# A change to a kernel

A Trainium2 kernel in raw Bass. Each change is traced through the code before it is run; then its result is given, and at the end why.

## The inputs

From the reference program:

~~~python
D_MODEL = 1024
BATCH = 1
SEQ = 256
DEPTH = 4
HEAD_DIM = 64
ROT_DIM = HEAD_DIM // 4
ROPE_THETA = 500000.0
N_MIXERS = 3
A_HEADS = D_MODEL // HEAD_DIM
A_KV_HEADS = 4
A_WINDOW = 128
WIN_BLK = 128
B_HEADS = D_MODEL // HEAD_DIM
B_GROUPS = ((128, 1), (512, 4), (2048, 16))
C_HEADS = D_MODEL // HEAD_DIM
MOBA_BLOCK = 256
MOBA_TOPK = 3
MOBA_QCHUNK = 16
D_FF = ((8 * D_MODEL + 3 * 256 - 1) // (3 * 256)) * 256
DN_ALPHA = (2 * DEPTH) ** 0.25
DN_BETA = (8 * DEPTH) ** -0.25
LN_EPS = 1e-5
NEG = -1e30
DEPTH_2 = 2
MEM_TOKENS = 256
N_BRANCH = 4
BRANCH_DIM = 512
CONV_DIM = 512
CONV_WIDTH = 3
DSA_HEADS = 8
DSA_HEAD_DIM = 64
IDX_HEADS = 8
IDX_DIM = 64
TOPK_MAX = 256
Q_BLOCK = 128
HG_HEADS = 4
HG_DK = 128
HG_DV = 128
HG_CHUNK = 64
MEM_HEADS = 4
MEM_HEAD_DIM = 128
ROT_DIM_2 = DSA_HEAD_DIM // 4
FFN_DIM = ((8 * D_MODEL // 3 + 255) // 256) * 256
EPS = 1e-6
IN_COLS = sum(SPLIT_SIZES)
_drawn_inputs = setup_inputs
def setup_inputs(seed=0):
    out = dict(first_inputs(seed))
    for name, value in second_inputs(seed + 1).items():
        if name != "x":
            out[name + "_2"] = value
    return out
def setup_inputs(seed=0):
    import zlib
    import numpy as np
    out = dict(_drawn_inputs(seed))
    spreads = {}
    factors = {'a_b_qkv': 2.876,
     'a_sinks': 5.562,
     'dsa_q_norm_2': 8.0,
     'dsa_k_norm_2': 8.0,
     'hgrn_lower_bounds_2': 4.111,
     'hgrn_out_norm_2': 5.581,
     'mem_norm_2': 8.0,
     'mem_q_norm_2': 8.0,
     'mem_k_norm_2': 8.0,
     'norm_ffn_2': 2.752}
    for name, (base, spread) in spreads.items():
        noise = np.random.default_rng([zlib.crc32(name.encode()), seed]).standard_normal(out[name].shape)
        drawn = base * np.exp(spread * noise) if base else spread * noise
        out[name] = __import__('jax').numpy.asarray(drawn.astype(out[name].dtype))
    for name, factor in factors.items():
        out[name] = (out[name] * factor).astype(out[name].dtype)
    return out
~~~

## The kernel

This version passes the check below. Parts that the changes do not touch are left out, as marked.

~~~python
from contextlib import ExitStack
import concourse.bass as bass
from concourse import mybir
import numpy as np
F32 = mybir.dt.float32
F32R = mybir.dt.float32r
I32 = mybir.dt.int32
ALU = mybir.AluOpType
ACT = mybir.ActivationFunctionType
AX = mybir.AxisListType
P = 128
SEQ, D = 256, 1024
T = SEQ // P
KC = D // P
NW = 512
# ... lines 16 to 18 left out
SLOTS = 3
HD, ROT = 64, 16
HALF = ROT // 2
# ... lines 22 to 29 stand in the diff
TOPK = min(256, SEQ // 4)
GRP = 8
HG, HGD, HGC = 4, 128, 64
# ... lines 33 to 44 left out
    def did(self, ins):
        ins.then_inc(self.sem, 1)
        self.n += 1
    def settle(self, but=0):
        self.eng.wait_ge(self.sem, self.n - but)
def build(nc, x_in, positions, ln_g, ln_b, a_w_qkv, a_b_qkv, a_sinks, a_w_o, a_b_o, b_w_qkv, b_w_o, c_w_qkv, c_w_o,
# ... lines 51 to 53 left out
    with ctx:
        def sb(name, shape, dt=F32):
            return ctx.enter_context(nc.sbuf_tensor(name, shape, dt))
# ... lines 57 to 64 left out
        sinks = sb("sinks", [P, 2, 16])
# ... lines 66 to 74 left out
        sm = sb("sm", [P, 3, 768])
        pts = sb("pts", [P, 2, 768])
        masks = sb("masks", [P, 5, SEQ])
# ... lines 78 to 83 left out
        arena = sb("arena", [P, AREA])
        convw = sb("convw", [P, DEPTH2, 3, 4])
        lbp = sb("lbp", [P, 8, HG])
        small = sb("small", [P, 112])
# ... lines 88 to 97 stand in the diff
        dlo = nc.alloc_sbuf_tensor_at("dlo", [P, 2, 2, D], F32R, offset=dn_off)
        dhi_at = {(0, 0): dn_off + 16 * D, (0, 1): dn_off + 20 * D, (1, 0): dn_off + 24 * D, (1, 1): sm_at + 4 * D}
# ... lines 100 to 114 left out
        dist = blk(0, SEQ).bitcast(I32)
        dwork = blk(1, SEQ).bitcast(I32)
# ... lines 117 to 120 left out
        HSTATE = [blk(0)[:, 0:512], blk(0)[:, 512:1024], blk(2)[:, 0:512]]
# ... lines 122 to 127 left out
        banks = {n: ctx.enter_context(nc.psum_tensor(f"bank_{n}", [P, 512], F32))
                 for n in ("L0", "L1", "S0", "S1", "T0", "T1", "O0", "O1")}
        LB, SB, TB, OB = (["L0", "L1"], ["S0", "S1"], ["T0", "T1"], ["O0", "O1"])
        QB = SB + LB
        ACC = [["S0", "S1"], ["O0", "O1"]]
# ... lines 133 to 135 left out
        aev, dev = sem("act_evacuated"), sem("dve_evacuated")
# ... lines 137 to 143 left out
        turn_done = sem("turn_done")
        rope_done = sem("rope_done")
        s_done = sem("s_done")
        ttr_done, nb_done = sem("ttr_done"), sem("nb_done")
# ... lines 148 to 161 left out
        dve_step, act_step, pool_step = sem("dve_step"), sem("act_step"), sem("pool_step")
        stages = []
# ... lines 164 to 170 stand in the diff
            return st
        def load_gains(rows, after):
            add("gains", rows=rows, after=after)
            n["gb"] += len(rows)
        def split(src, ready, dst, nkc=KC, inside=False):
# ... lines 176 to 186 left out
        def renorm(norm, dst, alpha, lhs=None, weights=None, bias=False):
            st = add("renorm", norm=norm, dst=dst, alpha=alpha, lhs=lhs, bias=bias, w=n["w"], gbv=n["gb"],
                     rows=x if norm == "layer" else r, second=second[0] if lhs else None,
# ... lines 190 to 220 left out
        def pair(lhs, loads, evac, kws):
# ... lines 222 to 231 left out
            which = "aev" if evac == "act" else "dev"
            n[which] += 4
            return [((aev, dev)[evac != "act"], n[which] - 1 + q) for q in range(2)]
        def pair_end():
            st = [q for q in stages if q["kind"] == "pair"][-1]
# ... lines 237 to 244 stand in the diff
        def rope(buf, nh, table, after):
            add("rope", buf=buf, nh=nh, table=table, after=after)
            n["rope"] += 1
            return (rope_done, n["rope"])
        def headnorm(buf, nh, hd, gain, after, gate=None):
            add("headnorm", buf=buf, nh=nh, hd=hd, gain=gain, after=after, gate=gate)
# ... lines 251 to 258 stand in the diff
            for st in fill:
                st["kind"] = "fill"
            bank0 = 0
# ... lines 262 to 268 stand in the diff
                        if used + width > NW:
# ... lines 270 to 278 stand in the diff
                n["p"] += 1
                n["tp"] += len(u["turns"])
                u["pta0"], u["by_act"] = n["pta"], [shared and q > 0 for q in range(len(u["turns"]))]
                n["pta"] += sum(u["by_act"])
                n["pt"] += len(u["turns"]) - sum(u["by_act"])
                if in_twos:
                    seg = u["seg0"] if i % 2 == 0 else seg
                    u["segs"] = [seg + 2 * b + i % 2 + 1 for b in range(u["banks"])]
                else:
                    u["segs"] = [u["seg0"] + b + 1 for b in range(u["banks"])]
            n["unit"] += len(units)
            return (o_done, n["unit"])
# ... lines 291 to 328 left out
        def causal(i, t):
            return (masks[:, i, P:SEQ], P) if t == 0 else (masks[:, i, :], SEQ)
# ... lines 331 to 335 left out
        for i in range(DEPTH):
            kind, j = i % 3, i // 3
            if kind == 0:
                qT = blk(0, 2048).rearrange("p (h s) -> p h s", s=SEQ)
                kT = blk(2, 1024).rearrange("p (h s) -> p h s", s=SEQ)
# ... lines 341 to 349 left out
                tks = [next_tok(), next_tok()]
# ... lines 351 to 354 left out
                k_ok = rope(heads(tks[0]), 8, 0, is_in[0])
                pair_end()
                q_ok = rope(heads(tks[1]), 8, 0, is_in[1])
                turn(tks[0], k_ok, kT)
                add("exp_table")
                add("biased_rows", inn=n["inn"])
# ... lines 361 to 369 stand in the diff
                    for t in range(T):
                        m, nk = causal(1, t)
                        rows.append(([(m, [(head_ap(qT, h, t * P, t * P + P),
                                            kT[HD * (h % 2):HD * (h % 2) + HD, kv, 0:nk], nk)])],
# ... lines 374 to 380 stand in the diff
                kT = [blk(3 + g).rearrange("p (h s) -> p h s", s=SEQ) for g in range(3)]
                vv = [blk(6 + g).rearrange("p (t c) -> p t c", t=T) for g in range(3)]
                def b_cols(which, g, half):
                    c0 = (g * 3 + which) * D + half * NW
                    return [(0, cols(b_w_qkv[j], c0, c0 + NW))]
                for half in range(2):
                    pend, todo = [], [(w, g) for g in range(3) for w in range(2)] + [(2, g) for g in range(3)]
                    if half == 0:
                        dsts = [next_tok(), next_tok()]
                        is_in = pair(lhs, [b_cols(0, 0, 0), b_cols(1, 0, 0)], "act",
                                     [dict(dst=dsts[0], after=[]), dict(dst=dsts[1], after=[])])
# ... lines 392 to 399 stand in the diff
                        if (which, g) == (2, 2):
                            add("exp_table")
                        st = linear(lhs, b_cols(which, g, half), NW, "act", dst=dst, after=after)
                        done = (aev, n["aev"])
                        if which < 2:
# ... lines 405 to 411 stand in the diff
                            hh = half * 8 + h
                            k0, nk = (P, P) if t == 0 else (0, SEQ)
                            prod = [(head_ap(qT[g], h, t * P, t * P + P), head_ap(kT[g], h, 0, nk), nk) for g in range(3)]
                            pieces = [(masks[:, 2:5, P:SEQ], prod)] if t == 0 else \
                                [(masks[:, 2:4, :], prod[0:2]), (masks[:, 4, :], prod[2:3])]
# ... lines 417 to 423 stand in the diff
                kT = blk(2, 2048).rearrange("p (h s) -> p h s", s=SEQ)
                vv = blk(4, 2048).rearrange("p (t c) -> p t c", t=T)
                def c_cols(c):
                    return [(0, cols(c_w_qkv[j], c * NW, (c + 1) * NW))]
                dsts = [next_tok(), next_tok()]
                is_in = pair(lhs, [c_cols(0), c_cols(1)], "act", [dict(dst=dsts[0], after=[]), dict(dst=dsts[1], after=[])])
# ... lines 430 to 437 stand in the diff
                    if c == 5:
                        add("exp_table")
                    st = linear(lhs, c_cols(c), NW, "act", dst=dst, after=[])
                    done = (aev, n["aev"])
                    if which < 2:
# ... lines 443 to 449 stand in the diff
                    for t in range(T):
                        m, nk = causal(0, t)
                        rows.append(([(m, [(head_ap(qT, h, t * P, t * P + P), head_ap(kT, h, 0, nk), nk)])],
# ... lines 453 to 459 stand in the diff
            if i == 1:
                add("bound_logs")
            lhs = renorm("layer", r, ALPHA, lhs, wo, bias)
            x_is = (x_ready, n["xr"])
# ... lines 464 to 473 left out
        ps2 = smflat[:, 0:3 * 512].rearrange("p (a b) -> p a b", a=3)
        def heads_of(buf, d):
            return buf.rearrange("p t (h d) -> p t h d", d=d)
        for l in range(DEPTH2):
# ... lines 478 to 482 left out
            mqT = blk(2).rearrange("p (h s) -> p h s", s=SEQ)
# ... lines 484 to 509 left out
            k_ok = headnorm(heads_of(ta, 128), 4, 128, gains[:, l, 384:512], k_in)
# ... lines 511 to 514 left out
            small_ok = (aev, n["aev"])
# ... lines 516 to 525 left out
            q_ok = headnorm(heads_of(tc, 128), 4, 128, gains[:, l, 256:384], is_in[1])
            gate_1 = gate(3, 1, ta)
            gate_st = stages[-1]
            gate_st["kind"] = "fill"
# ... lines 530 to 536 stand in the diff
            units = []
            for h in range(4):
                units.append(dict(dv=128, sink=None, rows=[
# ... lines 540 to 546 stand in the diff
            n["sel"] += T
            lift(3, ylhs, 1, gate_1, first=True)
            gate_0 = gate(1, 0, tb)
            headnorm(heads_of(tc, HD), 8, HD, gains[:, l, 0:64], dq_in)
# ... lines 551 to 557 stand in the diff
            conv_in = (aev, n["aev"])
            units = []
            for h in range(8):
                rows = []
                for t in range(T):
                    nk = P * (t + 1)
                    rows.append(([(sel[:, t, 0:nk], [(head_ap(dqT, h, t * P, t * P + P),
# ... lines 565 to 571 stand in the diff
            add("conv", l=l, after=conv_in)
            gate_00 = gate(0, 0, tc, inside=yb_split)
# ... lines 574 to 631 left out
        full, count = [], [0] * SLOTS
# ... lines 633 to 793 left out
        def _(act):
# ... lines 795 to 840 left out
            for st in stages:
# ... lines 842 to 850 left out
                elif st["kind"] == "bound_logs":
# ... lines 852 to 856 left out
                    act.activation(lbp[:, 5, :], lbp[:, 4, :], ACT.Ln, bias=1.0).then_inc(trig, 1)
# ... lines 858 to 898 left out
                elif st["kind"] == "turn":
                    for t in range(T):
# ... lines 901 to 921 stand in the diff
                        for q, (c0, c1) in enumerate(u["turns"]):
                            if u["by_act"][q]:
# ... lines 924 to 930 stand in the diff
                        act.wait_ge(rl_done, k + 1)
                        act.wait_ge(pv_done, k + 1)
                        for row, (_, _, o) in enumerate(u["rows"]):
                            ins = act.activation(o, banks[OB[k % 2]][:, row * u["dv"]:(row + 1) * u["dv"]], ACT.Copy,
                                                 scale=rl[:, k % 4, row:row + 1])
# ... lines 936 to 952 left out
                elif st["kind"] == "ffn":
                    w0, d0 = st["w"], st["d"]
                    then, mem_split = st["then"], st["mem_split"]
                    def hi_down(j):
# ... lines 957 to 960 left out
                        for k in range(2):
                            act.activation(dhi[d % 2, k][:, :], draw[:, d % 2, k, :], ACT.Copy).then_inc(dhi_done, 1)
# ... lines 963 to 1063 left out
        def _(dve):
# ... lines 1065 to 1113 left out
                    dve.tensor_tensor_reduce(out=smflat[:, 0:D], in0=st["dst"][:, t, :], in1=st["dst"][:, t, :], scale=1.0,
                                             scalar=0.0, op0=ALU.mult, op1=ALU.add,
                                             accum_out=vst[:, t:t + 1]).then_inc(var_done, 1)
# ... lines 1117 to 1120 left out
                    step.did(dve.scalar_tensor_tensor(out=x[:, t, :], in0=st["dst"][:, t, :], scalar=mv[:, t, 0:1],
                                                      in1=gb[:, 0, :], op0=ALU.subtract, op1=ALU.mult))
# ... lines 1123 to 1131 left out
                    dve.scalar_tensor_tensor(out=r[:, t, :], in0=st["dst"][:, t, :], scalar=rs[:, t:t + 1],
                                             in1=gb[:, 0, :], op0=ALU.mult, op1=ALU.mult).then_inc(x_ready, 1)
# ... lines 1134 to 1151 left out
                    dve.tensor_tensor(st["tk"][:, t, :], ps[:, :], abias[:, c0:c0 + NW], ALU.add).then_inc(dev, 1)
# ... lines 1153 to 1167 left out
            def lifted(w, t, half, bank, held, first=False):
                gate, gate_is = held
                h0 = half * NW
                dve.wait_ge(aev, gate_is)
                dve.wait_ge(lin_done, lin_at[w, t])
                if first:
                    dve.tensor_tensor(r[:, t, h0:h0 + NW], gate[:, t, :], banks[bank][:, :], ALU.mult).then_inc(dev, 1)
                else:
                    step.did(dve.tensor_tensor(gate[:, t, :], gate[:, t, :], banks[bank][:, :], ALU.mult))
                    step.settle()
                    dve.tensor_tensor(r[:, t, h0:h0 + NW], r[:, t, h0:h0 + NW], gate[:, t, :], ALU.add).then_inc(dev, 1)
            for st in stages:
                at = st["at"]
                if st["kind"] == "setup":
# ... lines 1182 to 1198 left out
                    src = ang
                    for part in PI_PARTS:
# ... lines 1201 to 1203 left out
                        src = r_
# ... lines 1205 to 1215 left out
                    for dst, a in ((rope_s, r_), (rope_c, c_)):
                        ins = dve.tensor_scalar(dst[:, :, :, :].rearrange("p b t c -> p (b t c)"), a, PI_IN, -PI_IN,
                                                ALU.min, ALU.max)
                        if dst is rope_s:
                            step.did(ins)
                    ins.then_inc(trig, 1)
# ... lines 1222 to 1238 stand in the diff
                    dve.tensor_tensor(lbp[:, 2, :], lbp[:, 1, :], lbp[:, 0, :], ALU.subtract).then_inc(trig, 1)
                    dve.wait_ge(trig, 5)
                    step.did(dve.scalar_tensor_tensor(out=lbp[:, 6, :], in0=lbp[:, 2, :], scalar=0.0, in1=lbp[:, 5, :],
                                                      op0=ALU.min, op1=ALU.subtract))
# ... lines 1243 to 1281 left out
                elif st["kind"] == "biased_rows":
                    dve.wait_ge(rows_full, 16 * st["inn"])
# ... lines 1284 to 1335 left out
                elif st["kind"] == "dup":
                    dve.wait_ge(rope_done, at["rope"])
                    dve.tensor_copy(st["buf"][:, :, :, HD:2 * HD], st["buf"][:, :, :, 0:HD]).then_inc(rope_done, 1)
                elif st["kind"] == "headnorm":
                    nh, hd = st["nh"], st["hd"]
                    dve.wait_ge(*st["after"])
                    dve.wait_ge(x_ready, at["xr"])
# ... lines 1343 to 1360 left out
                elif st["kind"] == "norms":
                    count = at["stat"]
                    if st["layer"]:
                        for t in range(T):
                            dve.wait_ge(dev, at["dev"] - 2 + 2 * t)
# ... lines 1366 to 1370 left out
                        for t in range(T):
                            dve.wait_ge(var_done, count + t + 1)
# ... lines 1373 to 1375 left out
                        for t in range(T):
                            dve.wait_ge(rstd_done, count + t + 1)
# ... lines 1378 to 1381 left out
                    dve.wait_ge(dev, at["dev"])
                    if at["xr"]:
                        dve.wait_ge(x_ready, at["xr"])
                    for t in range(T):
                        dve.tensor_tensor_reduce(out=blk(5 + t), in0=x[:, t, :], in1=x[:, t, :], scale=1.0, scalar=0.0,
                                                 op0=ALU.mult, op1=ALU.add, accum_out=vst[:, t:t + 1]).then_inc(var_done, 1)
                    for t in range(T):
                        dve.wait_ge(rstd_done, count + t + 1)
                        dve.scalar_tensor_tensor(out=r[:, t, :], in0=x[:, t, :], scalar=rs[:, t:t + 1], in1=mix_gain,
                                                 op0=ALU.mult, op1=ALU.mult).then_inc(x_ready, 1)
                elif st["kind"] == "attention":
                    U = st["units"]
                    if at["sel"]:
                        dve.wait_ge(sel_done, at["sel"])
# ... lines 1396 to 1417 stand in the diff
                            dve.wait_ge(pv_done, k - 1)
                        for q, (c0, c1) in enumerate(u["turns"]):
# ... lines 1420 to 1435 stand in the diff
                        if i < len(U):
                            maxima(i)
# ... lines 1438 to 1444 left out
                elif st["kind"] == "ffn":
                    w0, d0 = st["w"], st["d"]
                    then, mem_split = st["then"], st["mem_split"]
                    def lo_down(j):
                        d = d0 + j
                        for k in range(2):
                            dve.wait_ge(dhi_done, 2 * d + k + 1)
                            dve.tensor_tensor(dlo[:, d % 2, k, :], draw[:, d % 2, k, :], dhi[d % 2, k][:, :].bitcast(F32),
                                              ALU.subtract).then_inc(dlo_done, 1)
# ... lines 1454 to 1465 left out
                    def add_rows(t):
                        for h in range(2):
                            q = slice(h * NW, (h + 1) * NW)
                            dve.scalar_tensor_tensor(out=x[:, t, q], in0=x[:, t, q], scalar=st["alpha"],
                                                     in1=banks[ACC[t][h]][:, :], op0=ALU.mult, op1=ALU.add).then_inc(dev, 1)
# ... lines 1471 to 1582 left out
                elif st["kind"] == "decayed":
# ... lines 1584 to 1586 left out
                    dve.wait_ge(aev, st["aev_q"])
# ... lines 1588 to 1599 left out
                elif st["kind"] == "hgrn":
                    k = 1 if st["l"] > 0 else 0
                    ha, hd_, hp = st["counts"]
                    for t in range(T):
                        dve.wait_ge(hg_pe, hp + t + 1)
                        dve.tensor_tensor(tiled(5)[:, t, :].rearrange("p (h s) -> p h s", s=P),
                                          banks[SB[t]][:, :].rearrange("p (h s) -> p h s", s=P),
                                          chmask[:, :].unsqueeze(1).to_broadcast([P, HG, P]), ALU.mult).then_inc(hg_dve, 1)
# ... lines 1608 to 1622 left out
                elif st["kind"] == "select":
                    split_upto(st["fill"][0]["w"] + 1)
                    for t in range(T):
                        acc = score[t][:, 0, :]
                        for e in range(4):
                            k = at["rel"] + 4 * t + e
                            dve.wait_ge(rel_done, k + 1)
                            for q in range(2):
                                h = 2 * (2 * (e // 2) + q) + e % 2
                                rel, w = relu2[:, k % 2, q, 0:P * (t + 1)], iwb[:, t, h:h + 1]
# ... lines 1633 to 1638 left out
                                    step.did(ins)
                                    step.settle()
# ... lines 1641 to 1654 stand in the diff
                        dve.tensor_tensor(st["sel"][:, t, 0:P * (t + 1)], st["sel"][:, t, 0:P * (t + 1)], causal(0, t)[0],
                                          ALU.add).then_inc(sel_done, 1)
        @block.tensor
        def _(pe):
            held = {}
            def take(bank):
                if bank in held:
                    pe.wait_ge(*held.pop(bank))
            def turn_rows(st, t):
                pe.wait_ge(*st["when"][t])
                for g in range(2):
# ... lines 1666 to 1668 left out
                    for k in range(4):
                        c0 = (4 * g + k) * P
                        mm = pe.transpose(banks[name][:, k * P:(k + 1) * P], st["rows"][:, t, c0:c0 + P], ident[:, :])
                    mm.then_inc(tp_done, 1)
                    held[name] = (tlo_done, st["at"]["sg"] + 2 * t + g + 1)
            def turn_heads(st):
                at = st["at"]
                pe.wait_ge(*st["ready"])
                for t in range(T):
# ... lines 1678 to 1681 left out
                    mm.then_inc(tp_done, 1)
                    held[name] = (turn_done, at["turn"] + t + 1)
            def product(st, first=0, last=None):
# ... lines 1685 to 1689 left out
                for step_ in range(first, T * nkc if last is None else last):
# ... lines 1691 to 1698 left out
                    for b, kk in [divmod(2 * k, nkc), divmod(2 * k + 1, nkc)] if st["turned"] else [(0, k)]:
                        if t == 0 and b == 0 and kk % 2 == 0:
                            pe.wait_ge(ready, max(v[kk + 1] for v in values))
# ... lines 1702 to 1738 left out
            for st in stages:
# ... lines 1740 to 1802 left out
                elif st["kind"] == "attention":
                    U = st["units"]
                    pe.wait_ge(*st["first"])
                    def scores(i):
                        u, was = U[i], -1
                        for q, (row, off, width, bank, b0, m, products) in enumerate(u["pieces"]):
# ... lines 1809 to 1815 left out
                            if q + 1 == len(u["pieces"]) or u["pieces"][q + 1][3] != bank:
                                mm.then_inc(s_done, 1)
                                held[name] = (ttr_done, u["ttr0"] + q + 1)
                    def scores_of_two(i):
# ... lines 1820 to 1824 left out
                        for q, pieces in enumerate(zip(*(v["pieces"] for v in two))):
                            for e in range(len(pieces[0][6])):
                                for v, (row, off, width, bank, b0, m, products) in zip(two, pieces):
                                    qq, kk, nk = products[e]
                                    b1 = b0 + sum(c for _, _, c in products[:e])
                                    mm = pe.matmul(banks[name(v, bank)][:, b1:b1 + nk], qq, kk, start=True, stop=True)
                                    if e + 1 == len(products) and (q + 1 == len(v["pieces"]) or v["pieces"][q + 1][3] != bank):
                                        mm.then_inc(s_done, 1)
                                        held[name(v, bank)] = (ttr_done, v["ttr0"] + q + 1)
                    def turned(i):
                        u, k = U[i], at["unit"] + i
                        pe.wait_ge(p_done, k + 1)
                        for q, (c0, c1) in enumerate(u["turns"]):
                            name = TB[(u["tp0"] + q) % 2]
                            take(name)
                            for c in range(c0, c1, P):
                                mm = pe.transpose(banks[name][:, c - c0:c - c0 + P], st["ps"][:, k % 3, c:c + P], ident[:, :])
                            mm.then_inc(tp_done, 1)
                            held[name] = (pt_act_done, u["pta0"] + sum(u["by_act"][:q + 1])) if u["by_act"][q] else \
                                (pt_done, u["pt0"] + q + 1 - sum(u["by_act"][:q + 1]))
                    def values_(i):
# ... lines 1846 to 1848 left out
                        pe.wait_ge(pt_done, u["pt0"] + len(u["turns"]) - sum(u["by_act"]))
                        if any(u["by_act"]):
                            pe.wait_ge(pt_act_done, u["pta0"] + sum(u["by_act"]))
# ... lines 1852 to 1859 stand in the diff
                    for i in range(len(U) + 3):
                        if i == st["lead"]:
                            for late in st["behind"]:
# ... lines 1863 to 1875 left out
                elif st["kind"] == "ffn":
                    w0, d0, sg0, tp0, h0 = st["w"], st["d"], at["sg"], at["tp"], at["h"]
# ... lines 1878 to 1885 left out
                    def turned_hidden(j, t=None):
                        q = j + (t == 1)
                        name = TB[(tp0 + q) % 2]
                        pe.wait_ge(h_done, h0 + 1 + max(turn_of(j, t_) for t_ in ((0, 1) if t is None else (t,))))
# ... lines 1890 to 1894 left out
                        mm.then_inc(tp_done, 1)
                        held[name] = (tlo_done, sg0 + q + 1)
                    def down(j, t, ks=(0, 1)):
# ... lines 1898 to 1911 left out
                        if t == 1 and ks[-1] == 1:
                            mm.then_inc(down_done, 1)
                        elif j == FJ - 1 and t == 0:
                            mm.then_inc(sum_done, 1)
# ... lines 1916 to 2042 left out
~~~

## The check

Each version is built for the chip and then run in the instruction-level simulator with its race detector on. The run must end, and the outputs must be finite and agree with the reference within bounds. A version can fail by a data race, a semaphore race, a deadlock, NaN or inf, wrong values, a read of memory that it has not written, or a refusal by the build. The simulator fills memory that was never written with NaN and refuses most reads of bytes that still belong to an earlier tile. The race detector takes semaphore waits and drains, with what follows from them, as order. Queue order serves between TensorE's matmuls and transposes, except in the row-tile case below; on another engine it does not order a compute instruction's write after an earlier compute instruction's read, whatever the distance. It also counts as data races, when nothing orders them, two engines on one PSUM bank and 32-partition quadrant, reads included; two matmuls from different row tiles of one tiling mode into one bank and quadrant; and two Pool instructions in which different Q7 cores both read or both write the same 16 partitions, the cores being counted from each operand's start partition. A wait on an engine's compute instruction covers its earlier compute instructions. Most reads of SBUF or PSUM bytes last written under another tensor's name are refused, padding included.

## Change 1, to the kernel above

~~~diff
--- before.py
+++ after.py
@@ -22,8 +22,9 @@
 THETA = 500000.0
 DEPTH, DEPTH2 = 4, 2
 ALPHA = (2 * DEPTH) ** 0.25
-NEG = -1e30
+FAR = 1e30
 TAKEN = -3e38
+BY = -HD ** -0.5
 LN_EPS, RMS_EPS = 1e-5, 1e-6
 DILATIONS = (1, 4, 16)
 A_REACH, B_REACH = 127, 128
@@ -88,10 +89,10 @@
         vst, rs, mhalf = small[:, 0:16], small[:, 16:32], small[:, 32:48]
         mv = small[:, 48:52].rearrange("p (t s) -> p t s", s=2)
         mxs = small[:, 56:72].rearrange("p (u s) -> p u s", s=4)
-        mx1, nb, ls, rl, es = (small[:, q:q + 8].rearrange("p (u s) -> p u s", s=2) for q in range(72, 112, 8))
+        nb, ls, rl = (small[:, q:q + 8].rearrange("p (u s) -> p u s", s=2) for q in range(80, 104, 8))
         bns = sb("bns", [P, T, 2, 6])
         iwb = sb("iwb", [P, T, 8])
-        sk8 = sb("sk8", [P, 2, 16])
+        sk = sb("sk", [P, 2, 16])
         hdl = sb("hdl", [P, NCH * HG])
         m8 = sb("m8", [P, T, GRP])
         draw = nc.alloc_sbuf_tensor_at("draw", [P, 2, 2, D], F32, offset=dn_off)
@@ -164,7 +165,7 @@
         chunks = []
         lin_at, fin = {}, {}
         n = dict(lin=0, w=0, d=0, aev=0, dev=0, tp=0, sg=0, turn=0, rope=0, seg=0, unit=0, stat=0, ffn=0, gb=0,
-                 xr=0, h=0, ttr=0, p=0, pt=0, pta=0, rel=0, conv=0, hga=0, hgd=0, hgp=0, sel=0, inn=0)
+                 xr=0, h=0, ttr=0, p=0, pt=0, pta=0, nb=0, rel=0, conv=0, hga=0, hgd=0, hgp=0, sel=0, inn=0)
         def add(kind, **kw):
             st = dict(kind=kind, at=dict(n), deferred=False, **kw)
             stages.append(st)
@@ -237,8 +238,8 @@
             add("pair_end", of=st)
         def cols(w, c0, c1):
             return w[:, c0:c1].rearrange("(k p) n -> p k n", p=P)
-        def turn(src, ready, dst, nb_=4):
-            st = add("turn", src=src, ready=ready, dst=dst, nb=nb_)
+        def turn(src, ready, dst, nb_=4, by=1.0):
+            st = add("turn", src=src, ready=ready, dst=dst, nb=nb_, by=by)
             n["tp"] += T
             n["turn"] += T
             return st
@@ -251,8 +252,8 @@
             n["stat"] += 1
             n["rope"] += 1
             return (rope_done, n["rope"])
-        def attention(units, scale, ready, first, behind, lead=2, in_twos=False, fill=(), ps=sm, rounds=0, shared=False):
-            add("attention", units=units, scale=scale, ready=ready, first=first, behind=behind, lead=lead, in_twos=in_twos,
+        def attention(units, ready, first, behind, lead=2, in_twos=False, fill=(), ps=sm, rounds=0, shared=False):
+            add("attention", units=units, ready=ready, first=first, behind=behind, lead=lead, in_twos=in_twos,
                 fill=fill, ps=ps, qb=SB if fill else QB, rounds=rounds)
             for st in behind:
                 st["deferred"] = True
@@ -262,7 +263,8 @@
             for i, u in enumerate(units):
                 u["bank0"] = bank0
                 u["seg0"], u["ttr0"], u["p0"], u["tp0"], u["pt0"] = n["seg"], n["ttr"], n["p"], n["tp"], n["pt"]
-                u["pieces"], off, bank, used = [], 0, 0, 0
+                u["edge"] = edge = 1 if u["sink"] else 0
+                u["pieces"], off, bank, used = [], edge, 0, 0
                 for row, (pieces, _, _) in enumerate(u["rows"]):
                     for mask, products in pieces:
                         width = sum(c for _, _, c in products)
@@ -270,9 +272,11 @@
                             bank, used = bank + 1, 0
                         u["pieces"].append((row, off, width, bank, used, mask, products))
                         off, used = off + width, used + width
-                u["cols"], u["banks"] = off, bank + 1
+                u["banks"] = bank + 1
                 per_bank = 3 * P if off > NW else NW
-                u["turns"] = [(c, min(c + per_bank, off)) for c in range(0, off, per_bank)]
+                u["turns"] = [(c, min(c + per_bank, off)) for c in range(edge, off, per_bank)]
+                u["nb"] = n["nb"] + 1 if len(u["pieces"]) > len(u["rows"]) else None
+                n["nb"] += u["nb"] is not None
                 bank0 += u["banks"]
                 n["seg"] += u["banks"]
                 n["ttr"] += len(u["pieces"])
@@ -361,9 +365,9 @@
                 tk = next_tok()
                 linear(lhs, a_cols(1), NW, "bias", tk=tk, c=1, v=vv, inn=n["inn"])
                 ok = rope(heads(tk), 8, 0, (dev, n["dev"]))
-                turn(tks[1], q_ok, qT[:, 0:4])
+                turn(tks[1], q_ok, qT[:, 0:4], by=BY)
                 first = (turn_done, n["turn"])
-                behind = [turn(tk, ok, qT[:, 4:8])]
+                behind = [turn(tk, ok, qT[:, 4:8], by=BY)]
                 units = []
                 for h in range(16):
                     kv, rows = h // 4, []
@@ -374,7 +378,7 @@
                                      [vv[:, s, kv * HD:kv * HD + HD] for s in range(nk // P)],
                                      r[:, t, h * HD:h * HD + HD]))
                     units.append(dict(rows=rows, dv=HD, sink=(j, h)))
-                o_is = attention(units, HD ** -0.5, [(turn_done, n["turn"]), (dev, n["dev"])], first, behind, in_twos=True)
+                o_is = attention(units, [(turn_done, n["turn"]), (dev, n["dev"])], first, behind, in_twos=True)
                 wo, bias = a_w_o[j], True
             elif kind == 1:
                 qT = [blk(g).rearrange("p (h s) -> p h s", s=SEQ) for g in range(3)]
@@ -392,8 +396,8 @@
                         q_ok = rope(dsts[0].rearrange("p t (h d) -> p t h d", d=HD), 8, 0, is_in[0])
                         pair_end()
                         k_ok = rope(dsts[1].rearrange("p t (h d) -> p t h d", d=HD), 8, 0, is_in[1])
-                        turn(dsts[0], q_ok, qT[0])
-                        pend, todo = [(dsts[1], k_ok, kT[0])], todo[2:]
+                        turn(dsts[0], q_ok, qT[0], by=BY)
+                        pend, todo = [(dsts[1], k_ok, kT[0], 4, 1.0)], todo[2:]
                     for which, g in todo:
                         dst = vv[g] if which == 2 else next_tok()
                         after = [(o_done, n["unit"])] if which == 2 and n["unit"] else []
@@ -405,7 +409,7 @@
                             ok = rope(dst.rearrange("p t (h d) -> p t h d", d=HD), 8, 0, done)
                         for f in pend:
                             turn(*f)
-                        pend = [(dst, ok, (qT, kT)[which][g])] if which < 2 else []
+                        pend = [(dst, ok, (qT, kT)[which][g], 4, (BY, 1.0)[which])] if which < 2 else []
                     units = []
                     for pair_ in range(4):
                         for t, h in [(t, h) for t in range(T) for h in (2 * pair_, 2 * pair_ + 1)]:
@@ -417,7 +421,7 @@
                             rows = [(pieces, [vv[g][:, s, h * HD:h * HD + HD] for g in range(3) for s in range(nk // P)],
                                      r[:, t, hh * HD:hh * HD + HD])]
                             units.append(dict(rows=rows, dv=HD, sink=None))
-                    o_is = attention(units, HD ** -0.5, [(aev, n["aev"])], (turn_done, n["turn"]), [st], lead=1, in_twos=True, shared=True)
+                    o_is = attention(units, [(aev, n["aev"])], (turn_done, n["turn"]), [st], lead=1, in_twos=True, shared=True)
                 wo, bias = b_w_o[j], False
             else:
                 qT = blk(0, 2048).rearrange("p (h s) -> p h s", s=SEQ)
@@ -430,8 +434,8 @@
                 ok = rope(dsts[0].rearrange("p t (h d) -> p t h d", d=HD), 8, 0, is_in[0])
                 pair_end()
                 ok2 = rope(dsts[1].rearrange("p t (h d) -> p t h d", d=HD), 8, 0, is_in[1])
-                turn(dsts[0], ok, qT[:, 0:4])
-                pend = [(dsts[1], ok2, qT[:, 4:8])]
+                turn(dsts[0], ok, qT[:, 0:4], by=BY)
+                pend = [(dsts[1], ok2, qT[:, 4:8], 4, BY)]
                 for c in range(2, 6):
                     which, half = c // 2, c % 2
                     dst = vv[:, :, half * NW:(half + 1) * NW] if which == 2 else next_tok()
@@ -443,7 +447,7 @@
                         ok = rope(dst.rearrange("p t (h d) -> p t h d", d=HD), 8, 0, done)
                     for f in pend:
                         turn(*f)
-                    pend = [(dst, ok, (qT, kT)[which][:, 4 * half:4 * half + 4])] if which < 2 else []
+                    pend = [(dst, ok, (qT, kT)[which][:, 4 * half:4 * half + 4], 4, (BY, 1.0)[which])] if which < 2 else []
                 units = []
                 for h in range(16):
                     rows = []
@@ -453,7 +457,7 @@
                                      [vv[:, s, h * HD:h * HD + HD] for s in range(nk // P)],
                                      r[:, t, h * HD:h * HD + HD]))
                     units.append(dict(rows=rows, dv=HD, sink=None))
-                o_is = attention(units, HD ** -0.5, [(aev, n["aev"])], (turn_done, n["turn"]), [st], in_twos=True)
+                o_is = attention(units, [(aev, n["aev"])], (turn_done, n["turn"]), [st], in_twos=True)
                 wo, bias = c_w_o[j], False
             load_gains([ln_g[i, 0], ln_b[i, 0]], [o_is, (x_ready, n["xr"])])
             lhs = split(r, o_is, (xt_hi, xt_lo))
@@ -530,7 +534,7 @@
             add("select", iqT=iqT, kkT=kkT, sel=sel, ready=is_turned, fill=[gate_st])
             n["rel"] += 4 * T
             n["seg"] += 4 * T
-            turn(tc, q_ok, mqT)
+            turn(tc, q_ok, mqT, by=-128 ** -0.5)
             add("exp_table")
             st = linear(lhs, w_cols(C_DQ), NW, "act", dst=tc, after=[])
             dq_in = (aev, n["aev"])
@@ -540,7 +544,7 @@
                     ([(zeros[:, :], [(mqT[:, h, t * P:t * P + P], mkT[:, h, :], SEQ)])],
                      [mvv[:, s, h * 128:h * 128 + 128] for s in range(T)], ym[:, t, h * 128:h * 128 + 128])
                     for t in range(T)]))
-            o_is = attention(units, 128 ** -0.5, [], (turn_done, n["turn"]), [], fill=[st], ps=ps2, rounds=6)
+            o_is = attention(units, [], (turn_done, n["turn"]), [], fill=[st], ps=ps2, rounds=6)
             ylhs = split(ym, o_is, (yt_hi, yt_lo), nkc=4)
             lift(3, ylhs, 0, gate_0, first=True)
             add("topk", sel=sel, rounds=(6, TOPK // GRP))
@@ -551,7 +555,7 @@
             gate_1 = gate(1, 1, ta)
             q_ok = rope(heads_of(tc, HD), 8, 1, dq_in)
             linear(lhs, w_cols(C_AX), NW, "act", turned=True, dst=blk(0).rearrange("p (h s) -> p h s", s=SEQ), after=[])
-            turn(tc, q_ok, dqT)
+            turn(tc, q_ok, dqT, by=BY)
             add("exp_table")
             fill = [linear(lhs, w_cols(c0), NW, "act", turned=True, dst=blk(b_).rearrange("p (h s) -> p h s", s=SEQ), after=[])
                     for b_, c0 in ((1, C_AC), (2, C_AB))]
@@ -565,7 +569,7 @@
                                                       kkT[HD * (h % 2):HD * (h % 2) + HD, 0, 0:nk], nk)])],
                                  [dvv[:, s, :] for s in range(t + 1)], yb[:, t, h * HD:h * HD + HD]))
                 units.append(dict(rows=rows, dv=HD, sink=None))
-            o_is = attention(units, HD ** -0.5, [(aev, small_ok[1])], (turn_done, n["turn"]), [], in_twos=True, fill=fill,
+            o_is = attention(units, [(aev, small_ok[1])], (turn_done, n["turn"]), [], in_twos=True, fill=fill,
                              ps=ps2)
             ylhs = split(yb, o_is, (yt_hi, yt_lo), nkc=4, inside=True)
             yb_split = stages[-1]
@@ -901,21 +905,22 @@
                         act.wait_ge(tp_done, at["tp"] + t + 1)
                         act.activation(st["dst"][:, 0:st["nb"], t * P:t * P + P],
                                        banks[TB[(at["tp"] + t) % 2]][:, 0:st["nb"] * P].rearrange("p (h s) -> p h s", s=P),
-                                       ACT.Copy).then_inc(turn_done, 1)
+                                       ACT.Copy, scale=st["by"]).then_inc(turn_done, 1)
                 elif st["kind"] == "attention":
                     U = st["units"]
                     def exps(i):
                         u, k = U[i], at["unit"] + i
-                        act.wait_ge(nb_done, k + 1)
-                        if u["sink"]:
-                            j, h = u["sink"]
-                            step.did(act.activation(es[:, k % 4, 0:len(u["rows"])], nb[:, k % 4, 0:len(u["rows"])], ACT.Exp,
-                                                    bias=sinks[:, j, h:h + 1]))
+                        if u["nb"]:
+                            act.wait_ge(nb_done, u["nb"])
+                        else:
+                            act.wait_ge(ttr_done, u["ttr0"] + len(u["pieces"]))
                         for row in range(len(u["rows"])):
                             mine = [q for q in u["pieces"] if q[0] == row]
                             q = slice(mine[0][1], mine[-1][1] + mine[-1][2])
+                            if u["sink"]:
+                                q = slice(q.start - (row == 0), q.stop + (row > 0))
                             ins = act.activation(st["ps"][:, k % 3, q], st["ps"][:, k % 3, q], ACT.Exp, bias=nb[:, k % 4, row:row + 1],
-                                                 scale=st["scale"], accum_out=ls[:, k % 4, row:row + 1])
+                                                 scale=-1.0, accum_out=ls[:, k % 4, row:row + 1])
                         ins.then_inc(p_done, 1)
                     def copies(i):
                         u, k = U[i], at["unit"] + i
@@ -924,7 +929,7 @@
                                 if k >= 2:
                                     act.wait_ge(pv_done, k - 1)
                                 act.wait_ge(tp_done, u["tp0"] + q + 1)
-                                act.activation(pts[:, k % 2, c0:c1], banks[TB[(u["tp0"] + q) % 2]][:, 0:c1 - c0], ACT.Copy) \
+                                act.activation(pts[:, k % 2, c0 - u["edge"]:c1 - u["edge"]], banks[TB[(u["tp0"] + q) % 2]][:, 0:c1 - c0], ACT.Copy) \
                                    .then_inc(pt_act_done, 1)
                     def evacuate(i):
                         u, k = U[i], at["unit"] + i
@@ -1222,17 +1227,17 @@
                     step.settle()
                     dve.wait_ge(trig, 3)
                 elif st["kind"] == "masks":
-                    step.did(dve.tensor_scalar(masks[:, 0, :], dist, 0, NEG, ALU.is_lt, ALU.mult))
-                    step.did(dve.tensor_scalar(masks[:, 1, :], dist, A_REACH, NEG, ALU.is_gt, ALU.mult))
-                    step.did(dve.tensor_scalar(masks[:, 2, :], dist, B_REACH, NEG, ALU.is_gt, ALU.mult))
+                    step.did(dve.tensor_scalar(masks[:, 0, :], dist, 0, FAR, ALU.is_lt, ALU.mult))
+                    step.did(dve.tensor_scalar(masks[:, 1, :], dist, A_REACH, FAR, ALU.is_gt, ALU.mult))
+                    step.did(dve.tensor_scalar(masks[:, 2, :], dist, B_REACH, FAR, ALU.is_gt, ALU.mult))
                     for g, dil in enumerate(DILATIONS[1:]):
                         step.did(dve.tensor_scalar(dwork, dist, dil - 1, None, ALU.bitwise_and))
                         step.settle()
-                        step.did(dve.tensor_scalar(masks[:, 3 + g, :], dwork, 0, NEG, ALU.is_gt, ALU.mult))
+                        step.did(dve.tensor_scalar(masks[:, 3 + g, :], dwork, 0, FAR, ALU.is_gt, ALU.mult))
                         step.settle()
                     for q in range(1, 5):
                         step.did(dve.tensor_tensor(masks[:, q, :], masks[:, q, :], masks[:, 0, :], ALU.add))
-                    step.did(dve.tensor_scalar(sk8[:, :, :], sinks[:, :, :], HD ** 0.5, None, ALU.mult))
+                    step.did(dve.tensor_scalar(sk[:, :, :], sinks[:, :, :], -1.0, None, ALU.mult))
                     step.settle()
                 elif st["kind"] == "bound_logs":
                     dve.wait_ge(late_loaded, 16 * N_LATE)
@@ -1396,22 +1401,24 @@
                     def maxima(i):
                         u, k = U[i], at["unit"] + i
                         count = len(u["rows"])
-                        least = sk8[:, u["sink"][0], u["sink"][1]:u["sink"][1] + 1] if u["sink"] else TAKEN
+                        least = -TAKEN
+                        if u["sink"]:
+                            j, h = u["sink"]
+                            least, ends_ = sk[:, j, h:h + 1], st["ps"][:, k % 3, 0:3 * P + 2:3 * P + 1]
+                            step.did(dve.tensor_copy(ends_, sk[:, j, h:h + 1].to_broadcast([P, 2])))
                         for q, (row, off, width, bank, b0, m, products) in enumerate(u["pieces"]):
                             dve.wait_ge(s_done, u["segs"][bank])
                             shape = (lambda f: f) if len(m.shape) == 2 else \
                                 (lambda f: f.rearrange("p (g c) -> p g c", g=len(products)))
+                            acc = mxs[:, k % 4, q:q + 1] if u["nb"] else nb[:, k % 4, q:q + 1]
                             dve.tensor_tensor_reduce(out=shape(st["ps"][:, k % 3, off:off + width]),
                                                      in0=shape(banks[st["qb"][(u["bank0"] + bank) % len(st["qb"])]][:, b0:b0 + width]), in1=m,
-                                                     scale=1.0, scalar=least, op0=ALU.add, op1=ALU.max,
-                                                     accum_out=mxs[:, k % 4, q:q + 1]).then_inc(ttr_done, 1)
-                        dve.wait_ge(ttr_done, u["ttr0"] + len(u["pieces"]))
-                        mx, one = mxs[:, k % 4, 0:count], mx1[:, k % 4, 0:count]
-                        if len(u["pieces"]) > count:
-                            step.did(dve.tensor_reduce(one, mxs[:, k % 4, 0:len(u["pieces"])], AX.X, ALU.max))
-                            step.settle()
-                            mx = one
-                        dve.tensor_scalar(nb[:, k % 4, 0:count], mx, -st["scale"], None, ALU.mult).then_inc(nb_done, 1)
+                                                     scale=1.0, scalar=least, op0=ALU.add, op1=ALU.min,
+                                                     accum_out=acc).then_inc(ttr_done, 1)
+                        if u["nb"]:
+                            dve.wait_ge(ttr_done, u["ttr0"] + len(u["pieces"]))
+                            dve.tensor_reduce(nb[:, k % 4, 0:count], mxs[:, k % 4, 0:len(u["pieces"])], AX.X, ALU.min) \
+                               .then_inc(nb_done, 1)
                     def copies(i):
                         u, k = U[i], at["unit"] + i
                         if k >= 2:
@@ -1420,16 +1427,12 @@
                             if u["by_act"][q]:
                                 continue
                             dve.wait_ge(tp_done, u["tp0"] + q + 1)
-                            dve.tensor_copy(pts[:, k % 2, c0:c1], banks[TB[(u["tp0"] + q) % 2]][:, 0:c1 - c0]) \
+                            dve.tensor_copy(pts[:, k % 2, c0 - u["edge"]:c1 - u["edge"]], banks[TB[(u["tp0"] + q) % 2]][:, 0:c1 - c0]) \
                                .then_inc(pt_done, 1)
                     def reciprocal(i):
                         u, k = U[i], at["unit"] + i
                         count = len(u["rows"])
                         dve.wait_ge(p_done, k + 1)
-                        if u["sink"]:
-                            step.did(dve.tensor_tensor(ls[:, k % 4, 0:count], ls[:, k % 4, 0:count], es[:, k % 4, 0:count],
-                                                       ALU.add))
-                            step.settle()
                         dve.reciprocal(rl[:, k % 4, 0:count], ls[:, k % 4, 0:count]).then_inc(rl_done, 1)
                     steps = len(U) + 3
                     for i in range(steps):
@@ -1641,14 +1644,14 @@
                             ins.then_inc(rel_used, 1)
                             dve.wait_ge(rel_used, k + 1)
                     for t in range(T):
-                        step.did(dve.tensor_tensor(score[t][:, 0, :], score[t][:, 0, :], causal(0, t)[0], ALU.add))
+                        step.did(dve.tensor_tensor(score[t][:, 0, :], score[t][:, 0, :], causal(0, t)[0], ALU.subtract))
                 elif st["kind"] == "topk":
                     for i in range(*st["rounds"]):
                         best(i)
                     left = (TOPK // GRP) % 2
                     for t in range(T):
                         step.settle(1)
-                        step.did(dve.tensor_scalar(st["sel"][:, t, 0:P * (t + 1)], score[t][:, left, :], TAKEN / 2, NEG,
+                        step.did(dve.tensor_scalar(st["sel"][:, t, 0:P * (t + 1)], score[t][:, left, :], TAKEN / 2, FAR,
                                                    ALU.is_gt, ALU.mult))
                     for t in range(T):
                         step.settle(1 - t)
@@ -1852,8 +1855,11 @@
                         c = 0
                         for row, (_, vs, _) in enumerate(u["rows"]):
                             for q, v in enumerate(vs):
-                                mm = pe.matmul(banks[name][:, row * u["dv"]:(row + 1) * u["dv"]],
-                                               pts[:, k % 2, c * P:(c + 1) * P], v, start=(q == 0), stop=(q == len(vs) - 1))
+                                for e in range(2 if u["dv"] == HD else 1):
+                                    half = slice(e * HD, (e + 1) * HD) if u["dv"] == HD else slice(0, P)
+                                    mm = pe.matmul(banks[name][half, row * u["dv"]:(row + 1) * u["dv"]],
+                                                   pts[:, k % 2, c * P + half.start:c * P + half.stop], v,
+                                                   start=(q == 0), stop=(q == len(vs) - 1))
                                 c += 1
                         mm.then_inc(pv_done, 1)
                         held[name] = (o_done, k + 1)
~~~

### Trace

1. The hunks in order.
   - Constants: `NEG` becomes `FAR = 1e30`, and `BY = -HD ** -0.5` is added.
   - Small tiles: `mx1` and `es` go, `nb, ls, rl` stay at columns 80, 88 and 96 of `small`, and `sk8` becomes `sk`.
   - `n` gains `nb`.
   - `turn` gains `by`, used as the ACT copy scale. `attention` loses `scale`.
   - Units gain `edge` and `nb`, so `turns` start at `edge`.
   - Call sites for A, B, C, memory and DSA pass `by` for queries.
   - ACT `exps`: new waits, wider slices for sinks, scale -1.0.
   - `copies` on ACT and DVE: `pts` columns shift by `edge`.
   - Masks, `select` and `topk`: sign flipped.
   - DVE `maxima`: sink copy into `ps`, MIN reduction straight into `nb` where no second reduction is needed.
   - `reciprocal`: sink add removed.
   - PE values: output split into two 64-partition halves when `dv == HD`.

2. Sign algebra. Queries are turned with `scale=st["by"]`: BY = -(64 ** -0.5) = -0.125, and `-128 ** -0.5` also parses as a negative number. PSUM then holds -s. `op0=ALU.add` with a mask of 0, 1e30 or 2e30 gives -s or something huge. MIN gives nb = -max(s). `scale=-1.0` with `bias=nb` gives exp(s - max), and masked entries give exp(-1e30) = 0. The initial value `-TAKEN` is 3e38, which fits fp32. The algebra holds.

3. Does every query, and no key, get the factor?
   - A: both `qT` turns carry BY, and `turn(tks[0], k_ok, kT)` defaults to 1.0.
   - B, half 0: `turn(dsts[0], ..., by=BY)` and pending `(dsts[1], k_ok, kT[0], 4, 1.0)`. The rest use `(BY, 1.0)[which]`, as does half 1 from (0, 0) on.
   - C: chunks 0 and 1 carry BY; chunks 2 and 3 have which = 1, so 1.0.
   - Memory and DSA: `mqT` and `dqT` are scaled. The printed select turns nothing new.
   - The positional tuple (src, ready, dst, 4, by) matches the signature of `turn`.

4. Mask consumers. `select` now subtracts `causal`, so future scores become -1e30 as before. `topk` writes FAR where the score exceeds `TAKEN / 2` = -1.5e38, that is, where it was not taken. Then `causal` is added, giving at most 2e30. These agree with step 2.

5. Sink layout, unit A. edge = 1. Row 0 is at offset 1, width 128 (1..128); row 1 at offset 129, width 256 (129..384). `ends_` is `0:386:385`, columns 0 and 385. `exps` row 0 covers 0..128 and row 1 covers 129..385, so each accumulator holds exactly one exp(sink - max). `least` is `sk`, which puts the sink in the minimum as well. The sink tuple (0, 0) is non-empty, hence true. The removed `es` add is replaced exactly.

6. Turns and banks. off = 385 is not above NW = 512, so there is one turn, (1, 385), of width 384. PE transposes ps columns 1, 129 and 257 into bank columns 0, 128 and 256. The copy goes to `pts` 0..383, and the values use `c * P` for c = 0..2. Scores use `b0`, which excludes the edge. Columns 0 and 385 never reach the values.

7. Wait counts. A, C, memory and DSA have 2 pieces and 2 rows: `u["nb"]` is None, the accumulator index q equals the row, and ACT waits `ttr0 + 2`. B at t=0 has 1 piece and 1 row, also None. B at t=1 has 2 pieces and 1 row, so u["nb"] is 1, 2, 3... in order, one `nb_done` increment each. The pieces precede the reduction, and `wait_ge(ttr_done, ...)` stands before it. Counts and increments match.

8. Can ACT read `ends_` before it lands? The copy increments only `dve_step`, but it precedes both reductions on DVE, and ACT waits for the last of them; that wait covers earlier instructions. Its columns are disjoint from the reductions' outputs. `sk` was settled in the masks stage.

9. The sink copy stands ahead of the `s_done` wait. Could it overwrite `ps[k % 3]` while unit k-3 is still transposed or exponentiated? For k = 3 the bytes belong to unit 0. DVE `copies(0)` waits for unit 0's `tp_done`; PE transposed only after `p_done`, so that wait covers the exps too. The offsets in the DVE loop are left out. `steps = len(U) + 3` with `maxima(i)` first fits copies two steps back, which runs `copies(0)` at step 2, before `maxima(3)`. A three-step offset would expose the copy. But under `in_twos` the old reduction of an odd unit would then probably have been exposed too, since its scores are issued one step early. This remains the riskiest ordering.

10. First units of layer 3. Slots 1 and 2 reach smflat columns 1153 and 1921, inside dhi (1,1) at columns 1024..2047. Its readers are FFN matmuls, whose sums DVE consumes before the norms and the next layer. Order is there. All 386 columns read are rewritten under `sm`.

11. Reuse of `nb`, `ls` and `mxs`. Slot k % 4 of `nb` was read by exps(k-4). DVE's p_done waits in `reciprocal` for older units come before `maxima(k)`. ACT's overwrite of `ls` waits on unit k's reduction, which follows reciprocal(k-4) on DVE. `mxs` is read by the reduction that raises `nb_done`; exps waits on it and `p_done` returns to DVE. The removed settles guarded only the removed add and `mx1`.

12. Values split. For dv = 64, the stationary operand is `pts` [128, 64], the moving one `v` [128, 64], and the output is partitions 0..63, then 64..127. Start partitions 0 and 64 are legal column positions. K = 128, so there is one row tile. The Trainium skill's PSUM page states that first_mm clears the bank only on the quadrants written, so the e = 0 and e = 1 groups are independent though interleaved. Row 1's start clears row 0's bits after row 0 has finished, leaving its data. `pv_done` sits on the last matmul; the skill's TensorE page has matmuls completing in program order. For dv = 128 the slice is the full width.

13. New operands. `ends_` has a step of 385 elements along the partition, which is legal; the broadcast source repeats one element. MIN with a pointer initial value takes the place of MAX in the same form. `small` is large enough, and space grows nowhere. Hidden uses of `NEG`, `u["cols"]` or `es` cannot be seen; the printed ones are all converted.

14. No certain fault was found. The riskiest access is the early DVE write of `ends_`; the `tp_done` wait in `copies` closes it under the likely loop offsets. Next is the column-tiled value product, closed by per-quadrant clearing. The forecast is a pass.

Verdict before the run: it passes the check (chance of passing: 77 in 100).

### Result

The version passed the check. It also gave the right result on a Trainium2 chip.

## Why change 1 passed

A near version read memory that it had not written, or went out of bounds:

~~~text
RuntimeError: Attempt to read data for sbuf tensor pts (id: 20) accessed memory that's partially uninitialized
~~~

From that version to this one:

~~~diff
--- before.py
+++ after.py
@@ -264,5 +264,5 @@
                 u["bank0"] = bank0
                 u["seg0"], u["ttr0"], u["p0"], u["tp0"], u["pt0"] = n["seg"], n["ttr"], n["p"], n["tp"], n["pt"]
-                edge = 1 if u["sink"] else 0
+                u["edge"] = edge = 1 if u["sink"] else 0
                 u["pieces"], off, bank, used = [], edge, 0, 0
                 for row, (pieces, _, _) in enumerate(u["rows"]):
@@ -930,5 +930,5 @@
                                     act.wait_ge(pv_done, k - 1)
                                 act.wait_ge(tp_done, u["tp0"] + q + 1)
-                                act.activation(pts[:, k % 2, c0:c1], banks[TB[(u["tp0"] + q) % 2]][:, 0:c1 - c0], ACT.Copy) \
+                                act.activation(pts[:, k % 2, c0 - u["edge"]:c1 - u["edge"]], banks[TB[(u["tp0"] + q) % 2]][:, 0:c1 - c0], ACT.Copy) \
                                    .then_inc(pt_act_done, 1)
                     def evacuate(i):
@@ -1428,5 +1428,5 @@
                                 continue
                             dve.wait_ge(tp_done, u["tp0"] + q + 1)
-                            dve.tensor_copy(pts[:, k % 2, c0:c1], banks[TB[(u["tp0"] + q) % 2]][:, 0:c1 - c0]) \
+                            dve.tensor_copy(pts[:, k % 2, c0 - u["edge"]:c1 - u["edge"]], banks[TB[(u["tp0"] + q) % 2]][:, 0:c1 - c0]) \
                                .then_inc(pt_done, 1)
                     def reciprocal(i):
~~~

The easiest place to break was the column origin. In a sink unit `edge` is 1, so the single turn is (1, 385). The bank copy lands in columns 0 to 383, and the value matmuls slice `pts` from `c * P`, that is 0 to 383 for three chunks. The line that keeps the two together is `dve.tensor_copy(pts[:, k % 2, c0 - u["edge"]:c1 - u["edge"]], ...)`, with the edge stored by `u["edge"] = edge`. In these units `shared` is False, so DVE makes the copy. ACT copies only in the shared units, whose sink is None and whose edge is 0, so its matching line changes nothing there.

The near version copied to `c0:c1`, columns 1 to 384. The first value matmul of the first unit then reads columns 0 to 63, of which column 0 was never written. This fits the message: `pts` "partially uninitialized". That this matmul is the reader is likely; the message names only the tensor. The columns of `pts` are queries, so each query's probabilities would also sit one column late and feed the next query's output row.

The deciding rule, that most reads of memory the kernel has not written fail, comes from the check and the message.

The trace in hindsight. The forecast was right. Step 6 decided it: turn (1, 385), copy to columns 0 to 383, values from `c * P`; the recount agrees. The last step ranked the early `ends_` write as riskiest and did not single out this alignment. Step 10 is incomplete: it names only the FFN matmuls as readers of `dhi`, but `lo_down` on DVE reads `dhi[d % 2, k]` too. Steps 9, 11 and 14 rest on the left-out part of the DVE attention loop ("under the likely loop offsets"), and step 9's "probably have been exposed too" is a guess. Step 10 relies on feed-forward code that is partly left out. The pass settles, for the checker, the doubts about `ends_`, the reuse of `nb` and `ls`, and the column-tiled value matmuls; the chip run gave the right result as well.

To carry over. When a change adds an edge column to a source tile, check that the copy into the next tile subtracts it wherever the final reader still slices from column 0, so that every column read has been written.
